# A change to a kernel

A Trainium2 kernel in raw Bass. Each change is traced through the code before it is run; then its result is given, and at the end why.

## The inputs

From the reference program:

~~~python
D_MODEL = 1024
BATCH = 1
SEQ = 2048
DEPTH = 1
CHUNK = 64
WINDOW = 128
WIN_CHUNKS = WINDOW // CHUNK
A_HEADS = 8
A_KV_HEADS = 2
A_HEAD_DIM = 64
A_GROUP = A_HEADS // A_KV_HEADS
A_WIDTH = A_HEADS * A_HEAD_DIM
A_KV_WIDTH = A_KV_HEADS * A_HEAD_DIM
B_HEADS = 4
B_KEY_DIM = 64
B_VAL_DIM = 128
B_QK_WIDTH = B_HEADS * B_KEY_DIM
B_WIDTH = B_HEADS * B_VAL_DIM
B_GATE_RANK = 16
B_GATE_NORM = 16.0
N_BRANCHES = 2
RMS_EPS = 1e-6
NEG_INF = -1e30
SPLIT_SIZES = (A_WIDTH, A_KV_WIDTH, A_KV_WIDTH, A_WIDTH,
               B_QK_WIDTH, B_QK_WIDTH, B_WIDTH, B_WIDTH,
               B_GATE_RANK, N_BRANCHES * D_MODEL)
D_IN = (A_WIDTH + 2 * A_KV_WIDTH + A_WIDTH + 2 * B_QK_WIDTH + 2 * B_WIDTH
        + B_GATE_RANK + N_BRANCHES * D_MODEL)
kernel_name = "hybrid_swa_sink_gla_adaln"
_drawn_inputs = setup_inputs
def setup_inputs(seed: int = 0) -> dict:
    key = jax.random.key(seed)
    ks = jax.random.split(key, 14)
    f32 = jnp.float32
    x = jax.random.normal(ks[0], (BATCH, SEQ, D_MODEL), f32)
    c = jax.random.normal(ks[1], (BATCH, D_MODEL), f32)
    ada_w = jax.random.normal(ks[2], (DEPTH, D_MODEL, 3 * D_MODEL), f32) * (0.5 * D_MODEL ** -0.5)
    ada_b = jax.random.normal(ks[3], (DEPTH, 3 * D_MODEL), f32) * 0.02
    norm_g = 1.0 + 0.02 * jax.random.normal(ks[4], (DEPTH, D_MODEL), f32)
    w_in = jax.random.normal(ks[5], (DEPTH, D_MODEL, D_IN), f32) * (D_MODEL ** -0.5)
    w_alpha = jax.random.normal(ks[6], (DEPTH, B_GATE_RANK, B_QK_WIDTH), f32) * (B_GATE_RANK ** -0.5)
    b_alpha = jax.random.normal(ks[7], (DEPTH, B_QK_WIDTH), f32) * 0.1
    sinks = jax.random.normal(ks[8], (DEPTH, A_HEADS), f32) * 0.5
    head_norm_g = 1.0 + 0.02 * jax.random.normal(ks[9], (DEPTH, B_VAL_DIM), f32)
    w_branch_a = jax.random.normal(ks[10], (DEPTH, A_WIDTH, D_MODEL), f32) * (A_WIDTH ** -0.5)
    w_branch_b = jax.random.normal(ks[11], (DEPTH, B_WIDTH, D_MODEL), f32) * (B_WIDTH ** -0.5)
    w_out = jax.random.normal(ks[12], (DEPTH, D_MODEL, D_MODEL), f32) * (D_MODEL ** -0.5)
    final_norm_g = 1.0 + 0.02 * jax.random.normal(ks[13], (D_MODEL,), f32)
    return {"x": x, "c": c, "ada_w": ada_w, "ada_b": ada_b, "norm_g": norm_g,
            "w_in": w_in, "w_alpha": w_alpha, "b_alpha": b_alpha, "sinks": sinks,
            "head_norm_g": head_norm_g, "w_branch_a": w_branch_a, "w_branch_b": w_branch_b,
            "w_out": w_out, "final_norm_g": final_norm_g}
def setup_inputs(seed=0):
    import zlib
    import numpy as np
    out = dict(_drawn_inputs(seed))
    spreads = {}
    factors = {'ada_b': 5.238,
     'norm_g': 8.0,
     'b_alpha': 8.0,
     'sinks': 8.0,
     'head_norm_g': 29.23,
     'final_norm_g': 7.645}
    for name, (base, spread) in spreads.items():
        noise = np.random.default_rng([zlib.crc32(name.encode()), seed]).standard_normal(out[name].shape)
        drawn = base * np.exp(spread * noise) if base else spread * noise
        out[name] = __import__('jax').numpy.asarray(drawn.astype(out[name].dtype))
    for name, factor in factors.items():
        out[name] = (out[name] * factor).astype(out[name].dtype)
    return out
~~~

## The kernel

This version passes the check below. Parts that the changes do not touch are left out, as marked.

~~~python
import numpy as np
import concourse.bass as bass
from concourse import mybir
P = 128
D = 1024
SEQ = 2048
NT = 512
TILES = SEQ // NT
KB_D = D // P
TB = NT // P
CHUNK = 64
A_HEADS, A_GROUP, A_DIM = 8, 4, 64
# ... lines 13 to 16 left out
MASKED = 1e33
SINK_SCALE = 8.0
RSQRT_MAGIC = 0x5F3759DF
QA, KA, VA, GA, QB, KB, VB, GB, ZA, ZM = 0, 512, 640, 768, 1280, 1536, 1792, 2304, 2816, 2832
PANELS = [
    ("w_in", [(QA, 512)]),
    ("w_in", [(KA, 256), (QB, 256)]),
    ("w_in", [(GA, 512)]),
    ("w_in", [(KB, 256), (ZA, RANK)]),
    ("w_in", [(VB, 512)]),
# ... lines 27 to 36 left out
P_QA, P_KVQ, P_GA, P_KZ, P_VB, P_GB = range(6)
P_ZM = (6, 7, 9, 10)
P_BR = (8, 11)
P_OUT = (12, 13)
SLOTS = 4 * len(PANELS)
DUOS = 4 * len(PANELS)
RING = 7
# ... lines 44 to 49 stand in the diff
          final_g, ada_b_row, ident_in, suffix_in, chunks_in, dist_in, out):
    F32, F32R, I32 = mybir.dt.float32, mybir.dt.float32r, mybir.dt.int32
    ACT, ALU, AX = mybir.ActivationFunctionType, mybir.AluOpType, mybir.AxisListType
    KIB = 1024
    cursor = [(nc.sbuf_base + 63) // 64 * 64]
    def place(name, shape, dt=F32, at=None):
        size = 4 * int(np.prod(shape[1:]))
        offset = cursor[0] if at is None else at
        if at is None:
            cursor[0] += (size + 31) // 32 * 32
        return nc.alloc_sbuf_tensor_at(name, shape, dt, offset=offset)
    def region(kib):
        at = cursor[0]
        cursor[0] += kib * KIB
        return at
    r_h, r_y, r_qv, r_hi, r_lo = region(32), region(32), region(16), region(16), region(16)
    h_hi = place("h_hi", [P, KB_D, NT], F32R, at=r_h)
    h_lo = place("h_lo", [P, KB_D, NT], F32R, at=r_h + 16 * KIB)
# ... lines 68 to 71 left out
    res = place("res", [P, TB, D], at=r_y)
    squares = place("squares", [P, D], at=r_y + 16 * KIB)
# ... lines 74 to 77 left out
    xn = place("xn", [P, TB, D], at=r_qv)
# ... lines 79 to 81 left out
    qbT = place("qbT", [P, 2, NT], at=r_lo)
    kb = place("kb", [P, TB, 256], at=r_lo + 4 * KIB)
# ... lines 84 to 90 stand in the diff
    stage = [place(f"stage{i}", [P, 2, 512]) for i in range(STAGES)]
    kT = place("kT", [P, CHUNK + NT])
# ... lines 93 to 95 left out
    ident = place("ident", [P, P])
    suffix = place("suffix", [P, P])
    chunks = place("chunks", [P, 2])
    gate_row = place("gate_row", [P, D])
    final_row = place("final_row", [P, D])
# ... lines 101 to 110 stand in the diff
        a = used[0]
        used[0] += n
# ... lines 113 to 119 stand in the diff
    rs_x, rs_o, rs_f = cell(4), cell(16), cell(4)
    rs_m, rs_t = cell(16), cell(16)
# ... lines 122 to 124 left out
    acc = [psum(f"acc{i}", [P, 512]) for i in range(2)]
    ps_s = psum("ps_s", [P, 4, 256])
# ... lines 127 to 137 stand in the diff
        m_plain m_hi_ready m_ready res_ready res_squared result_ready
# ... lines 139 to 150 stand in the diff
     m_plain, m_hi_ready, m_ready, res_ready, res_squared, result_ready,
     dve_step, act_step, pool_step, pe_turn, pool_turn) = (S[n] for n in names)
    CONSTS = 12
    def may_fill(t, f):
        return t * (FILLS // 2) + (f // 2 + 1)
    def filled(t, f):
        return t * FILLS + (f + 1)
    def w_src(panel, duo):
        matrix = PANELS[panel][0]
        if matrix == "w_br":
            return (w_br_a if duo < 2 else w_br_b), 2 * P * (duo % 2)
        return (w_in if matrix == "w_in" else w_out), 2 * P * duo
# ... lines 163 to 196 stand in the diff
                    pool.wait_ge(stage_loaded[s], t * (16 * loads_tile[s]) + 16 * loads_upto[d])
                    pool.wait_ge(w_used, t * DUOS + (d + 1))
                    pool.sem_inc(pool_turn, 1)
                    if d // 4 == P_QA:
                        def split_as(z, k):
                            return z[:, r, k, :].rearrange("p (j g e) -> p j g e", g=2, j=4)
                        parts = [(split_as(w_split, k), split_as(w_split_lo, k),
                                  stage[s][:, k, :].rearrange("p (g j e) -> p j g e", g=2, j=4)) for k in range(2)]
                    else:
                        parts = [(w_split[:, r, :, :n], w_split_lo[:, r, :, :n], stage[s][:, :, :n])]
# ... lines 207 to 209 left out
                    pool.wait_ge(pool_step, t * DUOS + (d + 1))
                    for hi, lo, raw in parts:
                        last = nc.gpsimd.tensor_tensor(lo, raw, hi.bitcast(F32), ALU.subtract)
                    last.then_inc(w_ready, 1)
# ... lines 214 to 246 stand in the diff
                    mm(o, a_hi, b_lo, start=False, stop=False)
                    return first, mm(o, a_lo, b_hi, start=False, stop=stop)
                def weights(panel, k, cols):
                    r = (4 * panel + k // 2) % RING
                    return w_split[:, r, k % 2, cols], w_split_lo[:, r, k % 2, cols]
                def fill(f, panel, ks, first, last_fill, step, ready=None):
                    pe.wait_ge(acc_free[f % 2], may_fill(t, f))
# ... lines 254 to 260 stand in the diff
                        if first and k == 0:
                            product.then_inc(w_used, 1)
# ... lines 263 to 266 left out
                    last.then_inc(acc_full, 1)
                def transposed(panel, f, c0, b, ks, first, last_fill, ready=None):
                    b_hi, b_lo = b
                    def step(k, start, stop):
                        w_hi, w_lo = weights(panel, k, slice(c0, c0 + P))
                        return three(acc[f % 2][:], w_hi, w_lo, b_hi[:, k, :], b_lo[:, k, :], start, stop)
                    fill(f, panel, ks, first, last_fill, step, ready)
                def by_token(panel, f, i, n, a, first, last_fill, ready=None):
                    a_hi, a_lo = a
                    tok = slice(i * P, (i + 1) * P)
                    def step(k, start, stop):
                        w_hi, w_lo = weights(panel, k, slice(0, n))
                        return three(acc[f % 2][:, :n], a_hi[:, k, tok], a_lo[:, k, tok], w_hi, w_lo, start, stop)
                    fill(f, panel, ks_all, first, last_fill, step, ready)
                def evacuated(f):
                    pe.wait_ge(acc_free[f % 2], may_fill(t, f) + 1)
                ks_all = list(range(KB_D))
                h = (h_hi, h_lo)
                def dense(s):
                    panel, b = s // 4, s % 4
                    f = first_fill(s)
                    first, last_fill = b == 0, b == 3
# ... lines 289 to 305 stand in the diff
                        transposed(panel, f, b * P, h, ks_all, first, last_fill)
                    elif panel in P_BR:
# ... lines 308 to 313 left out
                    else:
                        by_token(panel, f, b, 512, (m_hi, m_lo), first, last_fill,
                                 ready=(m_ready, lambda k: k + 1, True) if panel == P_OUT[0] and first else None)
# ... lines 317 to 323 stand in the diff
                        pe.wait_ge(scores_read, t * 8 + u)
                    rows = slice(g * A_DIM, (g + 1) * A_DIM)
                    for j in range(A_GROUP):
# ... lines 327 to 334 stand in the diff
                    for half, c0 in ((0, P), (1, 0)):
                        for j in range(A_GROUP):
                            last = nc.tensor.transpose(ps_t[:, half, j * P:(j + 1) * P],
                                                       probs[:, u % 2, j, c0:c0 + P], ident[:])
                    last.then_inc(ptrans_full, 1)
# ... lines 340 to 346 stand in the diff
                    pe.wait_ge(ptrans_dve, t * 8 + (u + 1))
                    vc = slice(g * A_DIM, (g + 1) * A_DIM)
# ... lines 349 to 353 left out
                def y_transpose(n):
# ... lines 355 to 360 left out
                    src = ya if n < 4 else yb
# ... lines 362 to 402 left out
                def read_state(i):
# ... lines 404 to 409 left out
                    pe.sem_inc(pe_turn, 1)
                    for c2 in range(2):
                        tok = slice(i * P + c2 * CHUNK, i * P + (c2 + 1) * CHUNK)
# ... lines 413 to 416 left out
                                      qbT[rows, hp, tok], state[rows, (2 * i + c2) % 4, hp * P:(hp + 1) * P],
                                      start=True, stop=True)
# ... lines 419 to 430 stand in the diff
                        decay_logits()
                    if s == 19:
# ... lines 433 to 435 left out
                        key_values(s - 20)
                    if 21 <= s < 25:
# ... lines 438 to 451 stand in the diff
                if t is None:
                    dve.wait_ge(dve_step, steps[0])
                else:
                    dve.wait_ge(dve_step, t * DVE_TILE + (DVE_BEFORE + steps[0]))
# ... lines 456 to 485 stand in the diff
            V.memset(zaT[:], 1.0)
# ... lines 487 to 512 stand in the diff
            with dve.Fori(0, TILES) as t:
                def freed(f):
                    dve.wait_ge(acc_free[f % 2], may_fill(t, f) + 1)
                def gate(f, b, out_):
                    dve.wait_ge(gate_tanh, t * 8 + (b + 1))
                    V.scalar_tensor_tensor(out_, tmp[:, b % 2, :], 1.0, acc[f % 2][:], ALU.add, ALU.mult
                                           ).then_inc(acc_free[f % 2], 1)
                def bias_and_max(u):
                    pair, g, b = u // 2, u % 2, u % 2
                    dve.wait_ge(scores_full, t * 8 + (u + 1))
                    for j in range(A_GROUP):
                        slope = 2.0 ** -(A_GROUP * g + j + 1)
                        last = V.scalar_tensor_tensor(probs[:, b, j, CHUNK:256], dist[:, 1 if pair else 0, :],
                                                      -SINK_SCALE * slope, ps_s[:, j, 0:WIN], ALU.mult, ALU.add)
                    last.then_inc(scores_read, 1)
                    dve.wait_ge(scores_read, t * 8 + (u + 1))
                    link(V.tensor_reduce(out=maxs[:, u, :], in_=probs[:, b, :, CHUNK:256], op=ALU.max, axis=AX.X), t)
                    link(V.tensor_tensor(maxs[:, u, :], maxs[:, u, :], sink8[:, 4 * g:4 * g + 4], ALU.max), t)
                    V.tensor_tensor(esink[:, u, :], sink8[:, 4 * g:4 * g + 4], maxs[:, u, :], ALU.subtract)
                    V.tensor_scalar(nmax[:, u, :], maxs[:, u, :], -1.0 / SINK_SCALE, None, ALU.mult).then_inc(negmax, 1)
# ... lines 533 to 539 left out
                def scale_and_gate(u):
# ... lines 541 to 544 left out
                    for j in range(A_GROUP):
                        cols = slice((A_GROUP * g + j) * A_DIM, (A_GROUP * g + j + 1) * A_DIM)
# ... lines 547 to 549 left out
                def y_low(n):
                    dve.wait_ge(yT_hi_ready, t * 8 + (n + 1))
                    V.scalar_tensor_tensor(y_lo[:, n, :], ps_t[:, n % 2, :], 0.5 if n < 4 else half_g,
                                           y_hi[:, n, :].bitcast(F32), ALU.mult, ALU.subtract).then_inc(yT_ready, 1)
                def update_state(i):
                    dve.wait_ge(kv_full, t * 4 + (i + 1))
                    for c2 in range(2):
                        ch = 2 * i + c2
                        for hp in range(2):
                            cols = slice(hp * P, (hp + 1) * P)
# ... lines 560 to 562 left out
                                                          ALU.mult, ALU.add)
                        if c2 == 0:
# ... lines 565 to 570 stand in the diff
                        freed(first_fill(4 * P_ZM[2 * q + 1] + 2))
                        freed(first_fill(4 * P_ZM[2 * q + 1] + 3))
                    if n >= 2:
                        dve.wait_ge(m_ready, t * 8 + (n - 1))
                    dve.wait_ge(acc_full, filled(t, f))
                    V.scalar_tensor_tensor(tmp[:, j % 2, :], gate_a[:, j, :], 1.0, acc[f % 2][:], ALU.add, ALU.mult
                                           ).then_inc(acc_free[f % 2], 1)
                    dve.wait_ge(acc_full, filled(t, f + 1))
                    V.scalar_tensor_tensor(tmp2[:, j % 2, :], gate_b[:, j, :], 1.0, acc[(f + 1) % 2][:], ALU.add, ALU.mult
                                           ).then_inc(acc_free[(f + 1) % 2], 1)
                    freed(f)
                    freed(f + 1)
                    V.tensor_tensor(tmp[:, j % 2, :], tmp[:, j % 2, :], tmp2[:, j % 2, :], ALU.add).then_inc(m_plain, 1)
                    dve.wait_ge(m_hi_ready, t * 8 + (n + 1))
                    V.tensor_tensor(m_lo[:, n, :], tmp[:, j % 2, :], m_hi[:, n, :].bitcast(F32), ALU.subtract
                                    ).then_inc(m_ready, 1)
                for s in range(SLOTS):
# ... lines 588 to 590 left out
                    if panel == P_KVQ and b < 2 or panel == P_KZ:
                        dve.wait_ge(acc_full, filled(t, f))
# ... lines 593 to 599 stand in the diff
                    if panel == P_GA:
                        gate(f, b, ya[:, b, :])
# ... lines 602 to 615 stand in the diff
                    if s == 18:
                        dve.wait_ge(log_ready, t + 1)
                        V.scalar_tensor_tensor(la[:], ps_s[:], 0.0, lscr[:], ALU.min, ALU.subtract).then_inc(la_ready, 1)
# ... lines 619 to 621 left out
                    if s == 19:
                        dve.wait_ge(decay_ready, t + 1)
                        V.tensor_tensor(kb[:], kb[:], lscr[:], ALU.mult).then_inc(kb_ready, 1)
# ... lines 625 to 642 left out
                    if 27 <= s < 31:
# ... lines 644 to 653 stand in the diff
                        dve.wait_ge(acc_full, filled(t, f))
# ... lines 655 to 669 stand in the diff
            A = nc.scalar.activation
            steps = [0]
            ACT_BEFORE, ACT_TILE = 3, 5
            def link(ins, t=None):
                ins.then_inc(act_step, 1)
                steps[0] += 1
                if t is None:
                    act.wait_ge(act_step, steps[0])
                else:
                    act.wait_ge(act_step, t * ACT_TILE + (ACT_BEFORE + steps[0]))
            act.sem_inc(stored, 16)
            for dst, src in ((modb, ada_b), (norm_col, norm_g), (half_g, head_g),
# ... lines 682 to 684 left out
                             (final_row[:], final_g.partition_broadcast(P))):
# ... lines 686 to 709 stand in the diff
                for s in range(SLOTS):
# ... lines 711 to 713 left out
                    if panel in (P_QA, P_VB, P_GA, P_GB) + P_ZM or panel == P_KVQ and b >= 2:
                        act.wait_ge(acc_full, filled(t, f))
                    if panel == P_QA:
                        A(qT[:, b, :], a[:], ACT.Copy).then_inc(acc_free[f % 2], 1)
                    if panel == P_KVQ and b >= 2:
                        A(qbT[:, b - 2, :], a[:], ACT.Copy, scale=B_K ** -0.5).then_inc(acc_free[f % 2], 1)
# ... lines 720 to 748 left out
                    if 21 <= s < 25:
# ... lines 750 to 753 left out
                        for hd in range(B_HEADS):
                            hp, low = hd // 2, hd % 2
                            last = A(tmp2[:, 0, hd * B_V:(hd + 1) * B_V],
                                     (ps_o, ps_y)[low][:, hp * B_V:(hp + 1) * B_V], ACT.Square,
                                     accum_out=ssq_o[:, i * 4 + hd:i * 4 + hd + 1])
# ... lines 759 to 764 left out
                    if panel in P_BR:
# ... lines 766 to 776 stand in the diff
                        else:
                            act.wait_ge(res_squared, t * 4 + i)
                        act.wait_ge(res_ready, t * 8 + (5 + i))
                        A(squares[:], res[:, i, :], ACT.Square, accum_out=ssq_f[:, i:i + 1]).then_inc(res_squared, 1)
                assert steps[0] == ACT_TILE, steps
                for i in range(TB):
                    act.wait_ge(result_ready, t * 4 + (i + 1))
                    act.dma_start(out[bass.ds(t * NT + i * P, P), :], res[:, i, :]).then_inc(stored, 16)
def shape_constants():
    r = np.arange(P)
    ident = np.eye(P, dtype=np.float32)
# ... lines 788 to 794 left out
    first = np.where(seen & (key[None, :] >= CHUNK), d, np.float32(MASKED))
# ... lines 796 to 807 left out
    ident, suffix, chunks, dist = shape_constants()
# ... lines 809 to 826 left out
~~~

## The check

Each version is built for the chip and then run in the instruction-level simulator with its race detector on. The run must end, and the outputs must be finite and agree with the reference within bounds. A version can fail by a data race, a semaphore race, a deadlock, NaN or inf, wrong values, a read of memory that it has not written, or a refusal by the build. The simulator fills memory that was never written with NaN and refuses most reads of bytes that still belong to an earlier tile.

## Change 1, to the kernel above

~~~diff
--- before.py
+++ after.py
@@ -44,6 +44,7 @@
 STAGES = 2
 WIDTH = [sum(n for _, n in cols) for _, cols in PANELS]
 FILLS = SLOTS + 8
+MOD_GROUPS = [(0, D), (D, D + 512), (D + 512, 2 * D)]
 def first_fill(slot):
     return slot + sum(min(max(slot - 4 * p, 0), 4) for p in P_BR)
 def build(nc, x, c, ada_w, ada_b, norm_g, w_in, w_alpha, b_alpha, sinks, head_g, w_br_a, w_br_b, w_out,
@@ -84,7 +85,7 @@
     la = place("la", [P, TB, 256], at=r_lo + 8 * KIB)
     lscr = place("lscr", [P, TB, 256], at=r_lo + 12 * KIB)
     m_lo = place("m_lo", [P, KB_D, NT], F32R, at=r_lo)
-    ada_ss = [place(f"ada_ss{k}", [P, 2 * D], at=(r_h if k < 4 else r_y) + 8 * KIB * (k % 4)) for k in range(KB_D)]
+    ada_ss = [place(f"ada_ss{k}", [P, 2 * D], at=(r_y if k < 4 else r_h) + 8 * KIB * (k % 4)) for k in range(KB_D)]
     ada_gt = [place(f"ada_gt{k}", [P, D], at=r_hi + 4 * KIB * k) for k in range(KB_D)]
     w_split = place("w_split_hi", [P, RING, 2, 512], F32R)
     w_split_lo = place("w_split_lo", [P, RING, 2, 512], F32R)
@@ -101,10 +102,11 @@
     w_al = place("w_al", [RANK + 1, 256])
     zaT = place("zaT", [RANK + 1, NT])
     za = place("za", [P, TB, RANK])
-    cb = place("cb", [P, KB_D, P], at=cursor[0])
+    ones = place("ones", [P, P], at=r_y + 8 * KIB)
     tmp = place("tmp", [P, 2, 512])
     tmp2 = place("tmp2", [P, 2, 512])
     small = place("small", [P, 336])
+    h_plain = [tmp2[:, 0, :], tmp2[:, 1, :], tmp[:, 0, :], tmp[:, 1, :]]
     assert cursor[0] <= nc.sbuf_usable_end, cursor[0]
     used = [0]
     def cell(n):
@@ -113,7 +115,7 @@
         return small[:, a:a + n]
     c_col, c_tanh, c_silu = cell(8), cell(8), cell(8)
     shift, gscale, modb, norm_col = cell(8), cell(8), cell(16), cell(8)
-    half_g, sink8 = cell(1), cell(8)
+    half_g, sink8, ones_col = cell(1), cell(8), cell(1)
     maxs, nmax, esink, sums, rden = (cell(32).rearrange("p (u j) -> p u j", j=4) for _ in range(5))
     decay = cell(16)
     ssq_x, ssq_o, ssq_f = cell(4), cell(16), cell(4)
@@ -127,11 +129,13 @@
     ps_t = psum("ps_t", [P, 2, 512])
     ps_y = psum("ps_y", [P, 512])
     ps_o = psum("ps_o", [P, 512])
-    names = """consts_loaded c_loaded ss_loaded gt_loaded x_loaded res_loaded stored
+    first_banks = [ps_t[:, 0, :], ps_t[:, 1, :], ps_s[:, 0:2, :].rearrange("p a n -> p (a n)"),
+                   ps_s[:, 2:4, :].rearrange("p a n -> p (a n)"), ps_y[:], ps_o[:], ps_t[:, 0, :], ps_t[:, 1, :]]
+    names = """consts_loaded c_loaded stored
         w_ready w_used acc_full
-        zeroed c_tanh_done c_ready mod_full mod_ready gate_full gate_ready
-        x_squared x_scaled xT_full xT_plain h_hi_ready h_ready
-        gate_tanh
+        c_tanh_done ss_summed gt_summed mod_full gscale_ready gate_full gate_ready
+        x_squared x_scaled xT_full h_hi_ready h_ready
+        gate_tanh vT_full v_ready
         scores_full scores_read negmax probs_ready ptrans_full ptrans_act ptrans_dve pv_full y_scaled
         zaT_full zaT_ready z_full log_ready la_ready cum_full decay_ready kb_ready kv_full state_ready
         o_full o_squared o_gated yb_ready yT_full yT_hi_ready yT_ready
@@ -139,12 +143,17 @@
         dve_step act_step pool_step pe_turn pool_turn""".split()
     S = {n: nc.alloc_semaphore(n) for n in names}
     acc_free = [nc.alloc_semaphore(f"acc_free{i}") for i in range(2)]
+    xT_read = [nc.alloc_semaphore(f"xT_read{i}") for i in range(2)]
+    x_loaded = [nc.alloc_semaphore(f"x_loaded{i}") for i in range(TB)]
+    res_loaded = [nc.alloc_semaphore(f"res_loaded{i}") for i in range(TB)]
+    ss_loaded = [[nc.alloc_semaphore(f"ss_loaded{n}_{k}") for k in range(KB_D)] for n in range(len(MOD_GROUPS))]
+    gt_loaded = [nc.alloc_semaphore(f"gt_loaded{k}") for k in range(KB_D)]
     stage_loaded = [nc.alloc_semaphore(f"stage_loaded{i}") for i in range(STAGES)]
-    (consts_loaded, c_loaded, ss_loaded, gt_loaded, x_loaded, res_loaded, stored,
+    (consts_loaded, c_loaded, stored,
      w_ready, w_used, acc_full,
-     zeroed, c_tanh_done, c_ready, mod_full, mod_ready, gate_full, gate_ready,
-     x_squared, x_scaled, xT_full, xT_plain, h_hi_ready, h_ready,
-     gate_tanh,
+     c_tanh_done, ss_summed, gt_summed, mod_full, gscale_ready, gate_full, gate_ready,
+     x_squared, x_scaled, xT_full, h_hi_ready, h_ready,
+     gate_tanh, vT_full, v_ready,
      scores_full, scores_read, negmax, probs_ready, ptrans_full, ptrans_act, ptrans_dve, pv_full, y_scaled,
      zaT_full, zaT_ready, z_full, log_ready, la_ready, cum_full, decay_ready, kb_ready, kv_full, state_ready,
      o_full, o_squared, o_gated, yb_ready, yT_full, yT_hi_ready, yT_ready,
@@ -163,34 +172,39 @@
     loads_of = [len(PANELS[d // 4][1]) for d in range(DUOS)]
     loads_upto = [sum(n for e, n in enumerate(loads_of[:d + 1]) if e % STAGES == d % STAGES) for d in range(DUOS)]
     loads_tile = [sum(n for e, n in enumerate(loads_of) if e % STAGES == i) for i in range(STAGES)]
-    def x_tile(t):
-        return x[bass.ds(t * NT, NT), :].rearrange("(i p) d -> p i d", p=P)
+    def x_block(t, i):
+        return x[bass.ds(t * NT + i * P, P), :]
     block = nc.Block()
     with block:
         @block.sync
         def _(sp):
             sp.dma_start(c_col, c).then_inc(c_loaded, 16)
-            for k in range(KB_D):
-                sp.dma_start(ada_ss[k][:], ada_w[k * P:(k + 1) * P, 0:2 * D]).then_inc(ss_loaded, 16)
-            sp.dma_start(xn[:], x[0:NT, :].rearrange("(i p) d -> p i d", p=P)).then_inc(x_loaded, 16)
+            for i in range(TB):
+                sp.dma_start(xn[:, i, :], x[i * P:(i + 1) * P, :]).then_inc(x_loaded[i], 16)
+            def load_duo(d):
+                src, row = w_src(d // 4, d % 4)
+                col = 0
+                for first, n in PANELS[d // 4][1]:
+                    sp.dma_start(stage[d % STAGES][:, :, col:col + n],
+                                 src[row:row + 2 * P, first:first + n].rearrange("(k p) n -> p k n", p=P)
+                                 ).then_inc(stage_loaded[d % STAGES], 16)
+                    col += n
+            for d in range(STAGES):
+                load_duo(d)
+            for n, (m0, m1) in enumerate(MOD_GROUPS):
+                for k in range(KB_D):
+                    sp.dma_start(ada_ss[k][:, m0:m1], ada_w[k * P:(k + 1) * P, m0:m1]).then_inc(ss_loaded[n][k], 16)
             with sp.Fori(0, TILES) as t:
-                for d in range(DUOS):
-                    sp.wait_ge(w_ready, t * DUOS + (d + 1))
-                    src, row = w_src(d // 4, d % 4)
-                    col = 0
-                    for first, n in PANELS[d // 4][1]:
-                        sp.dma_start(stage[d % STAGES][:, :, col:col + n],
-                                     src[row:row + 2 * P, first:first + n].rearrange("(k p) n -> p k n", p=P)
-                                     ).then_inc(stage_loaded[d % STAGES], 16)
-                        col += n
-                sp.wait_ge(m_ready, t * KB_D + KB_D)
-                sp.dma_start(xn[:], x_tile((t + 1) % TILES)).then_inc(x_loaded, 16)
-                sp.dma_start(res[:], x_tile(t)).then_inc(res_loaded, 16)
-            sp.wait_ge(x_loaded, 16 * (TILES + 1))
+                for d in range(STAGES, DUOS + STAGES):
+                    sp.wait_ge(w_ready, t * DUOS + (d - STAGES + 1))
+                    load_duo(d % DUOS)
+            for xl in x_loaded:
+                sp.wait_ge(xl, 16 * (TILES + 1))
+            for i in range(STAGES):
+                sp.wait_ge(stage_loaded[i], TILES * (16 * loads_tile[i]) + 16 * loads_upto[i])
             sp.wait_ge(stored, 16 + 16 * TB * TILES)
         @block.gpsimd
         def _(pool):
-            pool.sem_inc(w_ready, STAGES)
             with pool.Fori(0, TILES) as t:
                 for d in range(DUOS):
                     n, r, s = WIDTH[d // 4], d % RING, d % STAGES
@@ -214,33 +228,24 @@
         @block.tensor
         def _(pe):
             mm = nc.tensor.matmul
-            def x_transpose(T, k):
-                if k == 0:
-                    pe.wait_ge(x_scaled, T + 1)
-                if k >= 2:
-                    pe.wait_ge(xT_plain, T * KB_D + (k - 1))
+            def x_transpose(bank, T, k):
                 for i in range(TB):
-                    last = nc.tensor.transpose(ps_t[:, k % 2, i * P:(i + 1) * P], xn[:, i, k * P:(k + 1) * P], ident[:])
+                    last = nc.tensor.transpose(bank[:, i * P:(i + 1) * P], xn[:, i, k * P:(k + 1) * P], ident[:])
                 last.then_inc(xT_full, 1)
             pe.sem_inc(w_used, RING - 1)
-            pe.wait_ge(c_ready, 1)
-            pe.wait_ge(ss_loaded, 16 * KB_D)
-            for j in range(16):
-                for k in range(KB_D):
-                    last = mm(acc[0][:, j:j + 1], ada_ss[k][:, j * P:(j + 1) * P], c_silu[:, k:k + 1],
-                              start=(k == 0), stop=(k == KB_D - 1))
-            last.then_inc(mod_full, 1)
             pe.wait_ge(consts_loaded, 16 * CONSTS)
-            for k in range(KB_D):
-                x_transpose(0, k)
-            pe.wait_ge(gt_loaded, 16 * KB_D)
-            for half in range(2):
-                if half:
-                    pe.wait_ge(gate_ready, 1)
-                for k in range(KB_D):
-                    last = mm(acc[1][:], cb[:, k, :], ada_gt[k][:, half * 512:half * 512 + 512],
-                              start=(k == 0), stop=(k == KB_D - 1))
-                last.then_inc(gate_full, 1)
+            pe.wait_ge(x_scaled, 1)
+            for k in range(6):
+                x_transpose(first_banks[k], 0, k)
+            for n, (m0, m1) in enumerate(MOD_GROUPS):
+                pe.wait_ge(ss_summed, n + 1)
+                for j in range(m0 // P, m1 // P):
+                    last = mm(acc[n // 2][:, j:j + 1], ada_ss[0][:, j * P:(j + 1) * P], ones_col,
+                              start=True, stop=True)
+                last.then_inc(mod_full, 1)
+            for k in (6, 7):
+                pe.wait_ge(xT_read[k % 2], 1)
+                x_transpose(first_banks[k], 0, k)
             with pe.Fori(0, TILES) as t:
                 def three(o, a_hi, a_lo, b_hi, b_lo, start, stop):
                     first = mm(o, a_hi, b_hi, start=start, stop=False)
@@ -254,7 +259,7 @@
                     for k in ks:
                         duo = 4 * panel + k // 2
                         if first and k % 2 == 0:
-                            pe.wait_ge(w_ready, t * DUOS + (duo + 1 + STAGES))
+                            pe.wait_ge(w_ready, t * DUOS + (duo + 1))
                         if ready is not None and k == ks[0] or ready is not None and ready[2]:
                             pe.wait_ge(ready[0], t * 8 + ready[1](k))
                         product, last = step(k, k == ks[0], k == ks[-1])
@@ -289,17 +294,8 @@
                     if panel == P_QA:
                         transposed(panel, f, b * P, h, ks_all, first, last_fill,
                                    ready=(h_ready, lambda k: k + 1, True) if first else None)
-                    elif panel == P_KVQ and b == 1:
-                        pe.wait_ge(acc_free[f % 2], may_fill(t, f))
-                        for i in range(TB):
-                            tok = slice(i * P, (i + 1) * P)
-                            for k in ks_all:
-                                w_hi, w_lo = weights(panel, k, slice(P, 2 * P))
-                                _, last = three(acc[f % 2][:, tok], h_hi[:, k, tok], h_lo[:, k, tok], w_hi, w_lo,
-                                             k == 0, k == KB_D - 1)
-                        last.then_inc(acc_full, 1)
                     elif panel == P_KVQ:
-                        transposed(panel, f, (0, 0, 256, 384)[b], h, ks_all, first, last_fill)
+                        transposed(panel, f, b * P, h, ks_all, first, last_fill)
                     elif panel in (P_GA, P_KZ, P_VB, P_GB):
                         by_token(panel, f, b, WIDTH[panel], h, first, last_fill)
                     elif panel in P_ZM:
@@ -317,7 +313,7 @@
                 def scores(u):
                     pair, g = u // 2, u % 2
                     if u == 0:
-                        evacuated(2)
+                        pe.wait_ge(gate_ready, 1)
                         evacuated(3)
                         evacuated(first_fill(4 * P_KVQ))
                     else:
@@ -327,8 +323,21 @@
                         last = mm(ps_s[:, j, 0:WIN], qT[rows, j, pair * P:(pair + 1) * P],
                                   kT[rows, pair * P:pair * P + WIN], start=True, stop=True)
                     last.then_inc(scores_full, 1)
+                def adaln_gate():
+                    pe.wait_ge(gt_summed, 1)
+                    for half in range(2):
+                        last = mm(ps_s[:, 2 * half:2 * half + 2, :], ones[:], ada_gt[0][:, half * 512:half * 512 + 512],
+                                  start=True, stop=True)
+                    last.then_inc(gate_full, 1)
+                def v_transpose():
+                    evacuated(first_fill(4 * P_KVQ + 1))
+                    for i in range(TB):
+                        last = nc.tensor.transpose(ps_t[:, 0, i * P:(i + 1) * P], tmp2[:, 0, i * P:(i + 1) * P], ident[:])
+                    last.then_inc(vT_full, 1)
                 def transpose_probs(u):
                     pe.wait_ge(probs_ready, t * 8 + (u + 1))
+                    if u == 0:
+                        pe.wait_ge(v_ready, t + 1)
                     if u:
                         pe.wait_ge(ptrans_act, t * 8 + u)
                         pe.wait_ge(ptrans_dve, t * 8 + u)
@@ -340,7 +349,7 @@
                 def attend(u):
                     pair, g = u // 2, u % 2
                     if u == 0:
-                        evacuated(first_fill(4 * P_KVQ + 1))
+                        pe.wait_ge(v_ready, t + 1)
                     else:
                         pe.wait_ge(y_scaled, t * 8 + u)
                     pe.wait_ge(ptrans_act, t * 8 + (u + 1))
@@ -419,12 +428,17 @@
                     last.then_inc(o_full, 1)
                 for s in range(SLOTS):
                     dense(s)
+                    if 0 <= s - 7 < 8:
+                        scores(s - 7)
                     if 0 <= s - 9 < 8:
                         attend(s - 9)
                     if 0 <= s - 8 < 8:
                         transpose_probs(s - 8)
-                    if 0 <= s - 7 < 8:
-                        scores(s - 7)
+                    if s == 4:
+                        with pe.If(t == 0):
+                            adaln_gate()
+                    if s == 6:
+                        v_transpose()
                     if s == 16:
                         za_transpose()
                     if s == 17:
@@ -438,14 +452,18 @@
                         read_state(s - 21)
                     if 27 <= s < 31:
                         y_transpose(s - 23)
-                    if 52 <= s:
-                        x_transpose(t + 1, 2 * (s - 52))
-                        x_transpose(t + 1, 2 * (s - 52) + 1)
+                    if 51 <= s < 55:
+                        for k in (2 * (s - 51), 2 * (s - 51) + 1):
+                            if k == 0:
+                                pe.wait_ge(x_scaled, (t + 1) + 1)
+                            if k >= 2:
+                                pe.wait_ge(xT_read[k % 2], (t + 1) * 4 + k // 2)
+                            x_transpose(ps_t[:, k % 2, :], t + 1, k)
         @block.vector
         def _(dve):
             V = nc.vector
             steps = [0]
-            DVE_BEFORE, DVE_TILE = 22, 82
+            DVE_BEFORE, DVE_TILE = 46, 86
             def link(ins, t=None):
                 ins.then_inc(dve_step, 1)
                 steps[0] += 1
@@ -456,30 +474,28 @@
             def rsqrt(out_, sq, n, count, t):
                 m, a = rs_m[:, :count], rs_t[:, :count]
                 link(V.tensor_scalar(m, sq, 1.0 / n, EPS, ALU.mult, ALU.add), t)
-                link(V.tensor_scalar(a.bitcast(I32), m.bitcast(I32), 1, None, ALU.logical_shift_right), t)
-                link(V.tensor_scalar(out_.bitcast(I32), a.bitcast(I32), -1.0, float(RSQRT_MAGIC), ALU.mult, ALU.add), t)
+                V.tensor_scalar(out_.bitcast(I32), m.bitcast(I32), -0.5, float(RSQRT_MAGIC), ALU.mult, ALU.add)
+                link(V.tensor_scalar(a, m, -0.5, None, ALU.mult), t)
                 for _ in range(3):
-                    link(V.tensor_tensor(a, out_, out_, ALU.mult), t)
-                    link(V.tensor_tensor(a, a, m, ALU.mult), t)
-                    link(V.tensor_scalar(a, a, -0.5, 1.5, ALU.mult, ALU.add), t)
-                    link(V.tensor_tensor(out_, out_, a, ALU.mult), t)
+                    if count == 1:
+                        link(V.scalar_tensor_tensor(m, out_, a, out_, ALU.mult, ALU.mult), t)
+                    else:
+                        link(V.tensor_tensor(m, out_, out_, ALU.mult), t)
+                        link(V.tensor_tensor(m, m, a, ALU.mult), t)
+                    link(V.scalar_tensor_tensor(out_, m, 1.5, out_, ALU.add, ALU.mult), t)
             def x_scale(T, t):
                 dve.wait_ge(x_squared, T + 1)
                 rsqrt(rs_x, ssq_x, D, TB, t)
                 for i in range(TB):
                     last = V.tensor_scalar(xn[:, i, :], xn[:, i, :], rs_x[:, i:i + 1], None, ALU.mult)
                 last.then_inc(x_scaled, 1)
-            def modulate(T, k):
-                for kk in (k, k + 1):
-                    if kk >= 2:
-                        dve.wait_ge(h_ready, T * KB_D + (kk - 1))
-                    dve.wait_ge(xT_full, T * KB_D + (kk + 1))
-                    V.tensor_scalar(tmp2[:, kk % 2, :], ps_t[:, kk % 2, :], gscale[:, kk:kk + 1], shift[:, kk:kk + 1],
-                                    ALU.mult, ALU.add).then_inc(xT_plain, 1)
-                for kk in (k, k + 1):
-                    dve.wait_ge(h_hi_ready, T * KB_D + (kk + 1))
-                    V.tensor_tensor(h_lo[:, kk, :], tmp2[:, kk % 2, :], h_hi[:, kk, :].bitcast(F32),
-                                    ALU.subtract).then_inc(h_ready, 1)
+            def affine(T, k, bank, buf):
+                dve.wait_ge(xT_full, T * KB_D + (k + 1))
+                V.tensor_scalar(buf, bank, gscale[:, k:k + 1], shift[:, k:k + 1], ALU.mult, ALU.add
+                                ).then_inc(xT_read[0], 1)
+            def h_low(T, k, buf):
+                dve.wait_ge(h_hi_ready, T * KB_D + (k + 1))
+                V.tensor_tensor(h_lo[:, k, :], buf, h_hi[:, k, :].bitcast(F32), ALU.subtract).then_inc(h_ready, 1)
             V.memset(kT[:, 0:CHUNK], 0.0)
             V.memset(v[:, 0, :], 0.0)
             V.memset(state[:, 3, :], 0.0)
@@ -487,26 +503,55 @@
             dve.wait_ge(c_tanh_done, 1)
             link(V.scalar_tensor_tensor(c_silu, c_tanh, 1.0, c_col, ALU.add, ALU.mult))
             link(V.tensor_scalar(c_silu, c_silu, 0.5, None, ALU.mult))
-            for k in range(KB_D):
-                last = V.tensor_copy(cb[:, k, :], c_silu[:, k:k + 1].to_broadcast([P, P]))
-            last.then_inc(c_ready, 1)
+            V.memset(ones_col, 1.0)
+            x_scale(0, None)
+            def weigh(parts, cols, loaded):
+                for k in range(KB_D):
+                    dve.wait_ge(loaded[k], 16)
+                    part, total = parts[k][:, cols], parts[0][:, cols]
+                    if k == 0:
+                        link(V.tensor_scalar(total, part, c_silu[:, 0:1], None, ALU.mult))
+                    elif k < KB_D - 1:
+                        link(V.scalar_tensor_tensor(total, part, c_silu[:, k:k + 1], total, ALU.mult, ALU.add))
+                    else:
+                        last = V.scalar_tensor_tensor(total, part, c_silu[:, k:k + 1], total, ALU.mult, ALU.add)
+                return last
+            for n, (m0, m1) in enumerate(MOD_GROUPS):
+                weigh(ada_ss, slice(m0, m1), ss_loaded[n]).then_inc(ss_summed, 1)
+            def finish_scale(n, k0):
+                four = slice(k0, k0 + 4)
+                link(V.tensor_tensor(gscale[:, four], acc[n][:, 8 + k0:12 + k0], modb[:, 8 + k0:12 + k0], ALU.add))
+                V.scalar_tensor_tensor(gscale[:, four], gscale[:, four], 1.0, norm_col[:, four], ALU.add, ALU.mult
+                                       ).then_inc(gscale_ready, 1)
+                dve.wait_ge(gscale_ready, n + 1)
+                dve.sem_inc(acc_free[n], 1)
             dve.wait_ge(consts_loaded, 16 * CONSTS)
+            dve.wait_ge(mod_full, 2)
+            V.tensor_tensor(shift, acc[0][:, 0:8], modb[:, 0:8], ALU.add)
+            finish_scale(0, 0)
+            affine(0, 0, first_banks[0], h_plain[0])
+            affine(0, 2, first_banks[2], h_plain[2])
+            h_low(0, 0, h_plain[0])
+            h_low(0, 1, h_plain[1])
+            dve.wait_ge(mod_full, 3)
+            finish_scale(1, 4)
+            dve.wait_ge(h_ready, 1)
+            affine(0, 4, first_banks[4], h_plain[0])
+            h_low(0, 2, h_plain[2])
+            h_low(0, 3, h_plain[3])
+            dve.wait_ge(h_ready, 3)
+            affine(0, 6, first_banks[6], h_plain[2])
+            for k in range(4, KB_D):
+                h_low(0, k, h_plain[k % 4])
             link(V.tensor_scalar(sink8, sink8, SINK_SCALE, None, ALU.mult))
             link(V.tensor_scalar(half_g, half_g, 0.5, None, ALU.mult))
-            x_scale(0, None)
-            dve.wait_ge(mod_full, 1)
-            V.tensor_tensor(shift, acc[0][:, 0:8], modb[:, 0:8], ALU.add)
-            link(V.tensor_tensor(gscale, acc[0][:, 8:16], modb[:, 8:16], ALU.add))
-            link(V.scalar_tensor_tensor(gscale, gscale, 1.0, norm_col, ALU.add, ALU.mult))
-            dve.sem_inc(acc_free[0], 1)
-            for k in range(0, KB_D, 2):
-                modulate(0, k)
-            for half in range(2):
-                cols = slice(half * 512, half * 512 + 512)
-                dve.wait_ge(gate_full, half + 1)
-                V.tensor_tensor(gate_row[:, cols], gate_row[:, cols], acc[1][:], ALU.add).then_inc(gate_ready, 1)
-            dve.wait_ge(gate_ready, 2)
-            dve.sem_inc(acc_free[1], 1)
+            dve.wait_ge(ss_summed, 3)
+            V.memset(ones[:], 1.0)
+            weigh(ada_gt, slice(0, D), gt_loaded).then_inc(gt_summed, 1)
+            dve.wait_ge(gate_full, 1)
+            V.tensor_tensor(gate_row[:], gate_row[:], ps_s[:].rearrange("p a n -> p (a n)"), ALU.add
+                            ).then_inc(gate_ready, 1)
+            dve.wait_ge(gate_ready, 1)
             link(V.tensor_scalar(gate_row[:], gate_row[:], 0.5, None, ALU.mult))
             assert steps[0] == DVE_BEFORE, steps
             steps[0] = 0
@@ -565,6 +610,13 @@
                             link(last, t)
                     last.then_inc(state_ready, 1)
                     dve.wait_ge(state_ready, t * 4 + (i + 1))
+                def normalise(blocks):
+                    i0, n = blocks[0], len(blocks)
+                    dve.wait_ge(res_squared, t * 4 + (i0 + n))
+                    rsqrt(rs_f[:, i0:i0 + n], ssq_f[:, i0:i0 + n], D, n, t)
+                    for i in blocks:
+                        V.scalar_tensor_tensor(res[:, i, :], res[:, i, :], rs_f[:, i:i + 1], final_row[:],
+                                               ALU.mult, ALU.mult).then_inc(result_ready, 1)
                 def merge(s, q, j):
                     f, n = first_fill(s), 4 * q + j
                     if j == 0:
@@ -593,7 +645,8 @@
                     if panel == P_KVQ and b == 0:
                         V.tensor_copy(kT[:, CHUNK:], a[:]).then_inc(acc_free[f % 2], 1)
                     if panel == P_KVQ and b == 1:
-                        V.tensor_copy(v[:, 1:, :].rearrange("p i c -> p (i c)"), a[:]).then_inc(acc_free[f % 2], 1)
+                        dve.wait_ge(h_ready, t * 8 + 8)
+                        V.tensor_copy(tmp2[:, 0, :], a[:]).then_inc(acc_free[f % 2], 1)
                     if panel == P_KZ:
                         V.tensor_copy(kb[:, b, :], a[:, 0:256])
                         V.tensor_copy(za[:, b, :], a[:, 256:256 + RANK]).then_inc(acc_free[f % 2], 1)
@@ -602,14 +655,16 @@
                     if panel == P_GB:
                         gate(f, 4 + b, yb[:, b, :])
                     if s == 6:
+                        dve.wait_ge(vT_full, t + 1)
+                        V.tensor_copy(v[:, 1:, :].rearrange("p i c -> p (i c)"), ps_t[:, 0, :]).then_inc(v_ready, 1)
                         dve.wait_ge(stored, t * (16 * TB) + 16)
                         V.memset(probs[:, :, :, 0:CHUNK], 0.0)
+                    if 0 <= s - 7 < 8:
+                        bias_and_max(s - 7)
                     if 0 <= s - 9 < 8:
                         scale_and_gate(s - 9)
                     if 0 <= s - 8 < 8:
                         denominators(s - 8)
-                    if 0 <= s - 7 < 8:
-                        bias_and_max(s - 7)
                     if s == 16:
                         dve.wait_ge(zaT_full, t + 1)
                         V.tensor_copy(zaT[0:RANK, :], ps_t[0:RANK, 0, :]).then_inc(zaT_ready, 1)
@@ -644,10 +699,12 @@
                         y_low(s - 23)
                     if panel in P_BR:
                         merge(s, P_BR.index(panel), b)
+                    if s == 55:
+                        normalise((2,))
                     if panel in P_OUT:
                         cols = slice(P_OUT.index(panel) * 512, P_OUT.index(panel) * 512 + 512)
-                        if s == 4 * P_OUT[0]:
-                            dve.wait_ge(res_loaded, t * 16 + 16)
+                        if panel == P_OUT[0]:
+                            dve.wait_ge(res_loaded[b], t * 16 + 16)
                         n = 4 * P_OUT.index(panel) + b
                         if n >= 2:
                             dve.wait_ge(res_ready, t * 8 + (n - 1))
@@ -655,15 +712,19 @@
                         V.tensor_tensor(tmp[:, b % 2, :], a[:], gate_row[:, cols], ALU.mult).then_inc(acc_free[f % 2], 1)
                         freed(f)
                         V.tensor_tensor(res[:, b, cols], res[:, b, cols], tmp[:, b % 2, :], ALU.add).then_inc(res_ready, 1)
-                    if s == 51:
+                    if s == 50:
                         x_scale(t + 1, t)
-                    if s >= 52:
-                        modulate(t + 1, 2 * (s - 52))
-                dve.wait_ge(res_squared, t * 4 + 4)
-                rsqrt(rs_f, ssq_f, D, TB, t)
-                for i in range(TB):
-                    V.scalar_tensor_tensor(res[:, i, :], res[:, i, :], rs_f[:, i:i + 1], final_row[:], ALU.mult, ALU.mult
-                                           ).then_inc(result_ready, 1)
+                    if 51 <= s < 55:
+                        k = 2 * (s - 51)
+                        if k:
+                            dve.wait_ge(h_ready, (t + 1) * KB_D + (k - 1))
+                        affine(t + 1, k, ps_t[:, 0, :], h_plain[0])
+                        h_low(t + 1, k, h_plain[0])
+                        h_low(t + 1, k + 1, h_plain[1])
+                    if s == 54:
+                        normalise((0, 1))
+                    if s == 55:
+                        normalise((3,))
                 assert steps[0] == DVE_TILE, steps
         @block.scalar
         def _(act):
@@ -686,24 +747,34 @@
                 act.dma_start(dst, src).then_inc(consts_loaded, 16)
             act.dma_start(w_al[0:RANK, :], w_alpha).then_inc(consts_loaded, 16)
             act.dma_start(w_al[RANK:RANK + 1, :], b_alpha).then_inc(consts_loaded, 16)
-            for k in range(KB_D):
-                act.dma_start(ada_gt[k][:], ada_w[k * P:(k + 1) * P, 2 * D:3 * D]).then_inc(gt_loaded, 16)
             act.wait_ge(c_loaded, 16)
             A(c_tanh, c_col, ACT.Tanh, scale=0.5).then_inc(c_tanh_done, 1)
-            def x_square(T, t):
-                act.wait_ge(x_loaded, 16 * T + 16)
-                for i in range(TB):
-                    square = A(squares[:], xn[:, i, :], ACT.Square, accum_out=ssq_x[:, i:i + 1])
-                    if i < TB - 1:
+            def x_square(T, t, blocks=(0, 1, 2, 3)):
+                junk = squares[:] if t is not None else tmp2[:].rearrange("p a n -> p (a n)")
+                for i in blocks:
+                    act.wait_ge(x_loaded[i], 16 * T + 16)
+                    square = A(junk, xn[:, i, :], ACT.Square, accum_out=ssq_x[:, i:i + 1])
+                    if i == 3:
+                        square.then_inc(x_squared, 1)
+                    else:
                         link(square, t)
-                square.then_inc(x_squared, 1)
-            def h_high(T, k):
-                act.wait_ge(xT_plain, T * KB_D + (k + 1))
-                A(h_hi[:, k, :], tmp2[:, k % 2, :], ACT.Copy).then_inc(h_hi_ready, 1)
-            act.wait_ge(mod_full, 1)
+            def affine(T, k, bank, buf):
+                act.wait_ge(xT_full, T * KB_D + (k + 1))
+                A(buf, bank, ACT.Identity, bias=shift[:, k:k + 1], scale=gscale[:, k:k + 1]).then_inc(xT_read[1], 1)
+            def h_high(T, k, buf):
+                act.wait_ge(xT_read[k % 2], T * 4 + (k // 2 + 1))
+                A(h_hi[:, k, :], buf, ACT.Copy).then_inc(h_hi_ready, 1)
             x_square(0, None)
+            act.wait_ge(ss_loaded[-1][KB_D - 3], 16)
             for k in range(KB_D):
-                h_high(0, k)
+                act.dma_start(ada_gt[k][:], ada_w[k * P:(k + 1) * P, 2 * D:3 * D]).then_inc(gt_loaded[k], 16)
+            for k in range(0, KB_D, 2):
+                act.wait_ge(gscale_ready, 1 + (k + 1) // 4)
+                if k >= 4:
+                    act.wait_ge(h_ready, k - 2)
+                affine(0, k + 1, first_banks[k + 1], h_plain[(k + 1) % 4])
+                h_high(0, k, h_plain[k % 4])
+                h_high(0, k + 1, h_plain[(k + 1) % 4])
             assert steps[0] == ACT_BEFORE, steps
             steps[0] = 0
             with act.Fori(0, TILES) as t:
@@ -766,11 +837,29 @@
                         n = 4 * P_BR.index(panel) + b
                         act.wait_ge(m_plain, t * 8 + (n + 1))
                         A(m_hi[:, n, :], tmp[:, b % 2, :], ACT.Copy).then_inc(m_hi_ready, 1)
-                    if s == 50:
-                        x_square(t + 1, t)
+                    if s == 4 * P_BR[1] + 2:
+                        act.wait_ge(m_ready, t * 8 + 6)
+                        for i in (0, 2):
+                            act.dma_start(xn[:, i, :], x_block((t + 1) % TILES, i)).then_inc(x_loaded[i], 16)
+                    if s == 4 * P_BR[1] + 3:
+                        act.wait_ge(m_ready, t * 8 + 8)
+                        act.dma_start(res[:, 0, :], x_block(t, 0)).then_inc(res_loaded[0], 16)
+                        for i in (1, 3):
+                            act.dma_start(xn[:, i, :], x_block((t + 1) % TILES, i)).then_inc(x_loaded[i], 16)
+                        for i in (1, 2, 3):
+                            act.dma_start(res[:, i, :], x_block(t, i)).then_inc(res_loaded[i], 16)
+                    if s == 48:
+                        x_square(t + 1, t, (0, 2))
+                    if s == 49:
+                        x_square(t + 1, t, (1, 3))
+                    if 51 <= s < 55:
+                        k = 2 * (s - 51)
+                        if k:
+                            act.wait_ge(h_ready, (t + 1) * KB_D + k)
+                        affine(t + 1, k + 1, ps_t[:, 1, :], h_plain[1])
+                        h_high(t + 1, k, h_plain[0])
+                        h_high(t + 1, k + 1, h_plain[1])
                     if s >= 52:
-                        h_high(t + 1, 2 * (s - 52))
-                        h_high(t + 1, 2 * (s - 52) + 1)
                         i = s - 52
                         if i == 0:
                             act.wait_ge(x_squared, t + 2)
~~~

### Trace

1. Inventory, in diff order.
- `MOD_GROUPS` is new. `ada_ss` swaps `r_y`/`r_h`. `ones` lies at `r_y + 8 KIB`, `cb` goes, `h_plain` views `tmp2`/`tmp`, and `ones_col` takes a cell.
- `first_banks` names six banks. Semaphores are split per block or chunk.
- SP: x blocks, two duos before the loop, ss pieces; loop shifted by `STAGES`. Pool loses its seed of `w_ready`.
- PE: transposes first, mod products from summed weights, the gate at s==4 under `pe.If(t == 0)`, V transposed at s==6, scores first, x transposes at 51..54.
- DVE: new `rsqrt`, `affine`/`h_low`, `weigh`, `finish_scale`, `normalise`.
- ACT: odd-k affine, `ada_gt` loads, x/res loads at 46 and 47, squares at 48 and 49.

2. Space. `cb` did not advance the cursor and `ones` overlays, so the cursor is unchanged. The printed cells of `small` sum to 24+40+10+160+16+24+24+32 = 330 of 336; lines 122 to 124 are left out. Semaphores: the new lists add 2+4+4+24+8 = 42 to about 65 named ones.

3. Step counts. `rsqrt` with count>1 links 1+1+9 = 11; with count 1 it links 1+1+6 = 8. Prologue: 2 + 11 + 3·7 + 2 + 2 + 7 + 1 = 46, equal to `DVE_BEFORE`. Per tile, the old 82 minus three calls of 15 leaves 37; now 11 (x) + 11 (o) + 11 (blocks 0,1) + 8 + 8 = 49, and 37+49 = 86. It agrees. ACT keeps three links in the prologue and three per tile for x (blocks 0, 2, 1; block 3 raises `x_squared`).

4. `rsqrt` arithmetic. The seed is magic − bits/2. `a = -0.5*m`, then m = out²·a and out = (m+1.5)·out, which is Newton. The seed write has no link, but the following `link` on `a` waits for a later instruction of the same strict FIFO engine. The fused form for count 1 uses `a` as a [P,1] scalar, which is legal.

5. Weight stream. SP in-loop d=2 waits `w_ready >= t*56+1`, so duo 0 has been split and stage 0 is free. d=57 loads duo 1 of the next tile after duo 55. The last tile leaves one extra duo per stage, and the tail wait covers `TILES*16*loads_tile + 16*loads_upto[i]`. PE's `duo + 1` matches the removed seed.

6. Prologue sums. `weigh` folds k into `ada_ss[0]`, with c_silu per partition; PE multiplies by `ones_col`. Group 0 writes acc[0] columns 0..7, group 1 acc[0] 8..11, group 2 acc[1] 12..15 (`n // 2`). `finish_scale(0,0)` reads acc[0] 8:12 and `finish_scale(1,4)` reads acc[1] 12:16. DVE waits `mod_full` 2 before touching acc[0], so PE is then in the other bank. `acc_free[0]` and `acc_free[1]` each become 1, the value `may_fill(0, 0/1)` needs.

7. Does `h_hi` overwrite `ada_ss[4]` and `ada_ss[5]` at `r_h` while DVE still sums? All three `weigh` calls precede `finish_scale`, and ACT's first `h_high` sits behind `gscale_ready` 1. Closed. `ones` covers part of `ada_ss[1]`, read only by DVE earlier in its own order; the memset stands after `ss_summed` 3.

8. Prologue h. Banks 0..5 are distinct: ps_t two, ps_s two, ps_y, ps_o. k=6 reuses ps_t 0 after `xT_read[0] >= 1`, k=7 after `xT_read[1] >= 1`. ACT waits for gscale are 1,1,2,2 for k=0,2,4,6. Buffers: ACT affine(5) into plain[1] waits h_ready 2; affine(7) waits 4; DVE affine(4) waits 1 and affine(6) waits 3. Each is exactly the last reader of that buffer. ACT's square junk in tmp2 ends before `x_squared`, which precedes `x_scaled` and `xT_full`.

9. Gate now overlaps tile 0. `ada_gt` spans `r_hi` and `r_lo` while slots 0..4 run. qbT at `r_lo` is written at slot 6; PE reaches dense(6) only after `gt_summed` at slot 4, and `ada_gt[4]` was last read before that. Where qT, ya and probs lie is left out (lines 68 to 71, 74 to 77 and 79 to 81). The `stored` wait before the probs memset suggests `r_y`; DVE reaches it after `gate_full`. Can it deadlock? DVE waits `gate_full`; PE needs fills 0..4, freed by ACT for fills 0..3, and fill 4 needs only fill 2's release. Fill 6 needs DVE, after the gate. No cycle.
`adaln_gate` writes ps_s as [P,2,256] from 512 columns: one bank, contiguous, equal element count. Bank 3's ACT read precedes h_ready 4, which PE has waited for. The Trainium skill (PSUM) allows one matmul up to one bank of 512 fp32.

10. V path. Fill 5 now gives Vᵀ (columns 128..255, `b * P`), copied to tmp2[0] after h_ready t*8+8. PE waits `evacuated(5)`, transposes into ps_t bank 0, and DVE copies it to v. The u=0 probs transpose waits `v_ready`, so bank 0 is free. Removing `evacuated(2)`: fill 4's `may_fill` is the same value, already waited for.

11. Reordered scores. bias_and_max(u) overwrites probs[u%2]; transpose_probs(u-2) ran in PE's previous slot, before scores(u), so `scores_full` covers it. attend(u-2) needs only earlier slots' copies and scaling, and transpose_probs(u-1) needs earlier probs. No printed wait closes a loop.

12. Early x loads. At s=46 ACT waits `m_ready` t*8+6, then fills xn blocks 0 and 2. If `gate_a`/`gate_b` each take 8 KiB of `r_qv`, those blocks cover j=0,1 of each, read by merges n=4,5; blocks 1 and 3 follow `m_ready` 8. The placements are in left-out lines, but the 4 KiB pattern fits. res loads follow m_ready 8, when all branch products are finished. `x_loaded[i]` reaches 16(t+2), as x_square(t+1) waits; the end value is 16·5.

13. Tail, t=0. PE k=2 waits xT_read[0] >= 5: 4 from the prologue plus 1. DVE at 52 waits h_ready 9; ACT waits 10 before tmp2[1] is rewritten. For tmp2[1]'s first reuse, ACT's waits on `m_ready` cover merge n=7. normalise(0,1) at 54 needs res_squared 2, from ACT slot 53. The s=55 call for block 2 needs 3, from ACT slot 54, whose res_ready 7 comes from DVE slot 54 before normalise. Block 3 comes after n=7. result_ready counts blocks in order 0,1,2,3.

14. Weighing. Counts, waits and buffers agree wherever printed. The riskiest new access is the `ada_gt` load and sum beside tile 0, closed by `pe.wait_ge(gt_summed, 1)` at slot 4 ahead of slot 6's qbT write; the early xn load rests on `act.wait_ge(m_ready, t * 8 + 6)`. Some doubt remains over unseen placements and the ps_s view's shape. The forecast is a pass.

Verdict before the run: it passes the check (chance of passing: 82 in 100).

### Result

The version passed the check.

## Why change 1 passed

A near version failed with a semaphore race:

~~~text
SemaphoreRace: DVE (I-3143) waits for semaphore $170 ss_loaded0 >= 16, which can be met by SP (I-116) (incremented it to 16) and also by SP (I-132) (incremented it to 48): on hardware the wait may pass after either.
~~~

From that version to this one (the hunks that bear on the fault; 4 others are left out):

~~~diff
--- before.py
+++ after.py
@@ -147,5 +147,5 @@
     x_loaded = [nc.alloc_semaphore(f"x_loaded{i}") for i in range(TB)]
     res_loaded = [nc.alloc_semaphore(f"res_loaded{i}") for i in range(TB)]
-    ss_loaded = [nc.alloc_semaphore(f"ss_loaded{k}") for k in range(KB_D)]
+    ss_loaded = [[nc.alloc_semaphore(f"ss_loaded{n}_{k}") for k in range(KB_D)] for n in range(len(MOD_GROUPS))]
     gt_loaded = [nc.alloc_semaphore(f"gt_loaded{k}") for k in range(KB_D)]
     stage_loaded = [nc.alloc_semaphore(f"stage_loaded{i}") for i in range(STAGES)]
@@ -192,7 +192,7 @@
             for d in range(STAGES):
                 load_duo(d)
-            for m0, m1 in MOD_GROUPS:
+            for n, (m0, m1) in enumerate(MOD_GROUPS):
                 for k in range(KB_D):
-                    sp.dma_start(ada_ss[k][:, m0:m1], ada_w[k * P:(k + 1) * P, m0:m1]).then_inc(ss_loaded[k], 16)
+                    sp.dma_start(ada_ss[k][:, m0:m1], ada_w[k * P:(k + 1) * P, m0:m1]).then_inc(ss_loaded[n][k], 16)
             with sp.Fori(0, TILES) as t:
                 for d in range(STAGES, DUOS + STAGES):
@@ -507,7 +506,7 @@
             V.memset(ones_col, 1.0)
             x_scale(0, None)
-            def weigh(parts, cols, loaded, count):
+            def weigh(parts, cols, loaded):
                 for k in range(KB_D):
-                    dve.wait_ge(loaded[k], count)
+                    dve.wait_ge(loaded[k], 16)
                     part, total = parts[k][:, cols], parts[0][:, cols]
                     if k == 0:
@@ -519,5 +518,5 @@
                 return last
             for n, (m0, m1) in enumerate(MOD_GROUPS):
-                weigh(ada_ss, slice(m0, m1), ss_loaded, 16 * (n + 1)).then_inc(ss_summed, 1)
+                weigh(ada_ss, slice(m0, m1), ss_loaded[n]).then_inc(ss_summed, 1)
             def finish_scale(n, k0):
                 four = slice(k0, k0 + 4)
@@ -767,5 +766,5 @@
                 A(h_hi[:, k, :], buf, ACT.Copy).then_inc(h_hi_ready, 1)
             x_square(0, None)
-            act.wait_ge(ss_loaded[KB_D - 3], 16 * len(MOD_GROUPS))
+            act.wait_ge(ss_loaded[-1][KB_D - 3], 16)
             for k in range(KB_D):
                 act.dma_start(ada_gt[k][:], ada_w[k * P:(k + 1) * P, 2 * D:3 * D]).then_inc(gt_loaded[k], 16)
~~~

The easiest place to break is the modulation load. SP issues three pieces of every `ada_ss[k]` back to back, with no wait between them, while DVE sums group by group. In the near version all three pieces of a k raised one `ss_loaded[k]`, and DVE waited for `16 * (n + 1)`. The message says that a wait for `ss_loaded0 >= 16` can be met by SP (I-116), which takes it to 16, or by SP (I-132), which takes it to 48. These are likely the first and third pieces of k=0.

The deciding rule comes from the message and from the Trainium skill's DMA page: a count below the total, shared by DMAs in flight that nothing orders, does not tell whose bytes have landed, so each such DMA that is waited for singly needs its own semaphore.

Here `.then_inc(ss_loaded[n][k], 16)` gives each of the 24 pieces its own semaphore, raised once in the prologue. `weigh(ada_ss, slice(m0, m1), ss_loaded[n])` then waits with `dve.wait_ge(loaded[k], 16)`, which only that piece can meet. The ACT wait became `act.wait_ge(ss_loaded[-1][KB_D - 3], 16)`, likewise tied to one DMA. The simulator pass does not settle what a chip would do.

The trace in hindsight. The forecast was right, but no step tested the decisive place. Step 1 says only "split per block or chunk", step 2 counts the 24 semaphores, and step 6 checks the sums without asking which DMA meets `dve.wait_ge(loaded[k], 16)`.

Step 2 is false in "about 65 named ones": `names` holds 58. With the 42 in the new lists, `acc_free` 2 and `stage_loaded` 2, the total is 104.

The link counts 46 and 86 in step 3 and the thresholds in steps 8 and 13 recount correctly. Steps 9 and 12 rested on left-out placements. The passing run settles their overlap doubts, and the doubt over the shape of the `ps_s` view, for the simulator only.

To carry over. When one load is cut into pieces that are issued without waits between them and consumed piece by piece, check that every increment which a wait does not count is ordered after the wait or after the increments that it counted; a semaphore for each piece is one way to get this.
